# A change to a kernel

A Trainium2 kernel in Tile. Each change is traced through the code before it is run; then its result is given, and at the end why.

## The inputs

From the reference program:

~~~python
D_MODEL = 1024
BATCH = 1
SEQ = 256
DEPTH = 1
CHUNK = 64
RET_HEADS = 4
RET_HEAD_DIM = D_MODEL // 8
RET_WIDTH = RET_HEADS * RET_HEAD_DIM
POOL_WINDOWS = (2, 4, 8, 16)
POOL_GROUPS = len(POOL_WINDOWS)
POOL_GROUP_DIM = D_MODEL // 8
POOL_WIDTH = POOL_GROUPS * POOL_GROUP_DIM
MIX_WIDTH = RET_WIDTH + POOL_WIDTH
IN_WIDTH = 4 * RET_WIDTH + POOL_WIDTH
D_FF = ((8 * D_MODEL // 3 + 127) // 128) * 128
CONV_WIDTH = 3
ROPE_BASE = 10000.0
LN_EPS = 1e-5
RMS_EPS = 1e-6
DEEPNORM_ALPHA = (2.0 * DEPTH) ** 0.25
DEEPNORM_BETA = (8.0 * DEPTH) ** -0.25
Q_BLOCK = 128
HG_HEADS = 8
HG_DK = 128
HG_DV = D_MODEL // HG_HEADS
HG_KW = HG_HEADS * HG_DK
HG_VW = HG_HEADS * HG_DV
FOX_HEADS = 8
FOX_DH = 128
FOX_W = FOX_HEADS * FOX_DH
MEM_LEN = 256
MEM_HEADS = 4
MEM_DH = D_MODEL // MEM_HEADS
D_FF_2 = 2816
N_BRANCH = 2
EPS = 1e-6
IN_SPLITS = [HG_KW, HG_KW, HG_VW, HG_VW, FOX_W, FOX_W, FOX_W, FOX_HEADS, N_BRANCH * D_MODEL]
IN_COLS = sum(IN_SPLITS)
def setup_inputs(seed=0):
    out = dict(first_inputs(seed))
    for name, value in second_inputs(seed + 1).items():
        if name != "x":
            out[name + "_2"] = value
    return out
def setup_inputs(seed=0):
    import zlib
    import numpy as np
    out = dict(_drawn_inputs(seed))
    spreads = {}
    factors = {'conv_b': 8.0, 'b_gate_2': 8.0, 'ffn2_pre_g_2': 3.106, 'ffn2_post_g_2': 4.236}
    for name, (base, spread) in spreads.items():
        noise = np.random.default_rng([zlib.crc32(name.encode()), seed]).standard_normal(out[name].shape)
        drawn = base * np.exp(spread * noise) if base else spread * noise
        out[name] = __import__('jax').numpy.asarray(drawn.astype(out[name].dtype))
    for name, factor in factors.items():
        out[name] = (out[name] * factor).astype(out[name].dtype)
    return out
~~~

## The kernel

This version passes the check below. Parts that the changes do not touch are left out, as marked.

~~~python
from contextlib import ExitStack
import concourse.bass as bass
import concourse.tile as tile
from concourse import mybir
from concourse._compat import with_exitstack
F32 = mybir.dt.float32
F32R = mybir.dt.float32r
U8 = mybir.dt.uint8
AF = mybir.ActivationFunctionType
ALU = mybir.AluOpType
MULT, ADD, SUB, MIN, MAX = ALU.mult, ALU.add, ALU.subtract, ALU.min, ALU.max
D = 1024
T = 256
KD = 8
NFF = 22
LN_EPS = 1e-5
RMS_EPS = 1e-6
ALPHA = 2.0 ** 0.25
RING = 6
RAW = 6
SLOTS = 54
COLS = [
    ("pool_scale", 4), ("ln1_g", 8), ("ln1_b", 8), ("conv_w0", 22), ("conv_w1", 22), ("conv_w2", 22),
    ("conv_b", 22), ("ln2_g", 8), ("ln2_b", 8), ("f1_pre", 8), ("f1_post", 8), ("mix_pre", 8),
    ("lb0", 8), ("lb1", 8), ("hg_g", 8), ("b_gate", 16), ("mix_post", 8), ("mem_pre", 8),
    ("mem_kv", 8), ("mem_post", 8), ("f2_pre", 8), ("f2_post", 8), ("fox_b", 1),
]
COL = {}
_n = 0
for _name, _w in COLS:
    COL[_name] = _n
    _n += _w
NCOL = _n
TAB = [("fmask", 256), ("ident", 128), ("sel", 8)]
TAB1 = [("ropeC", 256), ("ropeS", 256), ("dt", 1024), ("win", 1536)]
TOFF = {}
_n = 0
for _name, _w in TAB:
    TOFF[_name] = (_n, _w)
    _n += _w
NTAB = _n
for _name, _w in TAB1:
# ... lines 43 to 45 left out
LEVELS = (0, 1, 2, 4, 8, 16)
MOFF = [0, 128, 192, 256, 320, 384, 448]
FILL1, FILL2, FILL3, FILL4 = ["k"] * 4, ["k"] * 4, ["v"] * 2, ["v"] * 2
def make_plan():
    plan = []
    cnt = {}
    def add(name, n=1):
        for _ in range(n):
            plan.append((name, cnt.setdefault(name, 0)))
            cnt[name] += 1
    def fill(kinds):
        for k in kinds:
            add("mk") if k == "k" else add("mv", 2)
# ... lines 59 to 81 left out
    add("brb", 8)
    add("gt", 8)
    add("ga", 8)
    add("bra", 8)
    add("wo2", 8)
    fill(FILL4)
    add("mq", 8)
    add("mo", 8)
    for _ in range(NFF):
        add("gate2"), add("up2")
    add("down2", NFF)
    return plan
PLAN = make_plan()
NP = len(PLAN)
class Stream:
    def __init__(self, nc, w, raw_p, ring_p):
        self.nc, self.w, self.raw_p, self.ring_p = nc, w, raw_p, ring_p
        self.raw = {}
        self.parts = {}
        self.n_dma = self.n_hi = self.n_split = self.n_take = self.n_done = 0
    def _dma(self):
        t = self.raw_p.tile([128, 1024], F32, tag="raw", name="raw")
        self.nc.sync.dma_start(out=t, in_=self.w[self.n_dma])
        self.raw[self.n_dma] = t
        self.n_dma += 1
    def _hi(self):
        self.prefetch()
        hi = self.ring_p.tile([128, 1024], F32R, tag="hi", name="whi")
        self.nc.scalar.copy(out=hi, in_=self.raw[self.n_hi])
        self.parts[self.n_hi] = hi
        self.n_hi += 1
    def _lo(self):
        i = self.n_split
        if self.n_hi <= i:
            self._hi()
        lo = self.ring_p.tile([128, 1024], F32R, tag="lo", name="wlo")
        self.nc.vector.tensor_sub(out=lo, in0=self.raw.pop(i), in1=self.parts[i])
        self.parts[i] = (self.parts[i], lo)
        self.n_split += 1
        self.prefetch()
    def prefetch(self):
        while self.n_dma < min(NP, self.n_split + RAW):
            self._dma()
    def take(self, name):
        i = self.n_take
        assert PLAN[i][0] == name, (i, PLAN[i], name)
        while self.n_split <= i:
            self._lo()
        self.n_take += 1
        return self.parts[i]
    def done(self, n=1):
        for _ in range(n):
            del self.parts[self.n_done]
            self.n_done += 1
    def pump(self, lag=1, most=None):
        if most is None:
            most = 1 if self.n_hi - self.n_take >= RING - 2 else 2
        while most and self.n_hi < min(NP, self.n_done - lag + RING):
            self._hi()
            most -= 1
        self.flush(1)
    def flush(self, keep=0):
        while self.n_split < self.n_hi - keep:
            self._lo()
@with_exitstack
def tile_model(ctx: ExitStack, tc: tile.TileContext, w, xT, memT, memt, cols, tabs, masks, wpool, wfb, outT):
    nc = tc.nc
    PE, ACT, DVE = nc.tensor, nc.scalar, nc.vector
    const = ctx.enter_context(tc.tile_pool(name="const", bufs=1))
    raw_p = ctx.enter_context(tc.tile_pool(name="raw", bufs=RAW))
    ring_p = ctx.enter_context(tc.tile_pool(name="ring", bufs=RING))
    act_p = ctx.enter_context(tc.tile_pool(name="act", bufs=SLOTS))
    t1_p = ctx.enter_context(tc.tile_pool(name="t1", bufs=10))
    sm_p = ctx.enter_context(tc.tile_pool(name="sm", bufs=8))
    acc_p = ctx.enter_context(tc.tile_pool(name="acc", bufs=5, space=bass.MemoryType.PSUM))
    att_p = ctx.enter_context(tc.tile_pool(name="att", bufs=2, space=bass.MemoryType.PSUM))
    st_p = ctx.enter_context(tc.tile_pool(name="st", bufs=1, space=bass.MemoryType.PSUM))
    ctx.enter_context(tc.manual_schedule())
    def slot(name, dt=F32, shape=(128, 2, 256)):
        return act_p.tile(list(shape), dt, tag="u2", name=name)
    def t1(name="t1", dt=F32):
        return t1_p.tile([128, 256], dt, tag="t1", name=name)
    def small(name, n=2):
        return sm_p.tile([128, n], F32, tag="sm", name=name)
    def acc():
        return acc_p.tile([128, 512], F32, tag="acc", name="acc")
    def att():
        return att_p.tile([128, 512], F32, tag="att", name="att")
    class Act:
        def __init__(self, name, n, dt=F32, lazy=True):
            self.name, self.dt, self.t = name, dt, [None] * ((n + 1) // 2)
        def __getitem__(self, k):
            if self.t[k // 2] is None:
                self.t[k // 2] = slot(f"{self.name}{k // 2}", self.dt)
            return self.t[k // 2][:, k % 2, :]
        def pair(self, k):
            self[2 * k]
            return self.t[k]
    class HL:
        def __init__(self, name, n):
            self.h, self.l = Act(name + "h", n, F32R), Act(name + "l", n, F32R)
        def __getitem__(self, k):
            return self.h[k], self.l[k]
    c_sb = const.tile([128, NCOL], F32, name="c_sb")
    tab = const.tile([128, NTAB], F32, name="tab")
    mk_sb = const.tile([128, MOFF[-1]], U8, name="mk_sb")
# ... lines 188 to 191 left out
    wfb_sb = const.tile([128, 64], F32, name="wfb_sb")
    ones = const.tile([128, 1], F32, name="ones")
    eps = const.tile([128, 4], F32, name="eps")
    dummy = const.tile([128, 1], F32, name="dummy")
    sel = const.tile([40, 8], F32R, name="sel")
    onerow = const.tile([8, 256], F32, name="onerow")
    lb = const.tile([128, 2, 8], F32, name="lb")
    a_buf = [const.tile([128, 3, 2, 128], F32, name=f"a_buf{i}") for i in range(2)]
    def col(name, i):
        return c_sb[:, COL[name] + i:COL[name] + i + 1]
    def tb(name):
        a, n = TOFF[name]
        return tab[:, a:a + n]
    ident = tb("ident")
    EPS_LN, EPS_RMS, EPS_HALF = eps[:, 0:1], eps[:, 1:2], eps[:, 2:3]
    ws = Stream(nc, w, raw_p, ring_p)
    def mm3(out, wp, ws_, xp, start, stop):
        wh, wl = ws_(wp[0]), ws_(wp[1])
        PE.matmul(out=out, lhsT=wh, rhs=xp[0], start=start, stop=False)
        PE.matmul(out=out, lhsT=wh, rhs=xp[1], start=False, stop=False)
        PE.matmul(out=out, lhsT=wl, rhs=xp[0], start=False, stop=stop)
    def mm3i(out, xp, xs, wp, ws_, start, stop):
        xh, xl = xs(xp[0]), xs(xp[1])
        wh, wl = ws_(wp[0]), ws_(wp[1])
        PE.matmul(out=out, lhsT=xh, rhs=wh, start=start, stop=False)
        PE.matmul(out=out, lhsT=xh, rhs=wl, start=False, stop=False)
        PE.matmul(out=out, lhsT=xl, rhs=wh, start=False, stop=stop)
    def ksl(k):
        return lambda t: t[:, k * 128:(k + 1) * 128]
    def tok(a):
        return slice(a * 128, (a + 1) * 128)
    def project(name, hl, ps=None):
        wp = ws.take(name)
        ps = ps if ps is not None else acc()[:, 0:256]
        for k in range(KD):
            mm3(ps, wp, ksl(k), hl[k], k == 0, k == KD - 1)
        ws.done()
        return ps
    def project_i(name, hl, before_k=None, after=None):
        ps = [acc(), acc()]
        for p in range(4):
            if before_k:
                before_k(2 * p)
                before_k(2 * p + 1)
            wp = ws.take(name)
            for kk in range(2):
# ... lines 238 to 242 left out
            if after:
                after()
            elif not before_k and p < 3:
                step()
        return ps
    def wave(names, hl, before_k=None, order=range(KD), K=KD):
        wps = [ws.take(n) for n in names]
        pss = [acc() for _ in names]
        order = list(order)
        for j, k in enumerate(order):
            if before_k:
                before_k(k)
            for wp, ps in zip(wps, pss):
                mm3(ps[:, 0:256], wp, ksl(k), hl[k], j == 0, j == K - 1)
        ws.done(len(names))
        return [ps[:, 0:256] for ps in pss]
    bg, bg2 = [], []
    def run_bg(q):
        if q:
            g = q.pop(0)
            try:
                next(g)
                q.insert(min(len(q), 1), g)
            except StopIteration:
                pass
    def tick(n=1):
        for q in (bg, bg2):
            for _ in range(n):
                run_bg(q)
    def step(n=1):
        ws.pump()
        tick(n)
    def drain_bg():
        while bg or bg2:
            tick()
    def tok_sum(st, c, parts):
        for a in range(2):
            for j, p in enumerate(parts):
                PE.matmul(out=st[:, c + a:c + a + 1], lhsT=p[:, tok(a)], rhs=ones, start=j == 0,
                          stop=j == len(parts) - 1)
    def bcast(out, v):
        for a in range(2):
            PE.matmul(out=out[:, tok(a)], lhsT=v[:, a:a + 1].to_broadcast([128, 128]), rhs=ident, start=True,
                      stop=True)
    def rstd_tok(st, c, scale, eps_ap, name, n=2):
        r = small(name, n)
        ACT.activation(out=r, in_=st[:, c:c + n], func=AF.Sqrt, scale=scale, bias=eps_ap)
        DVE.reciprocal(out=r, in_=r)
        return r
    class Presum:
        def __init__(self, n, name):
            self.s, self.first, self.pend, self.name = None, None, None, name
        def add(self, a):
            if self.first is None:
                self.first = a
                return
            if self.pend is not None:
                if self.s is None:
                    self.s = t1(self.name)
                    DVE.tensor_add(out=self.s, in0=self.first, in1=self.pend)
                else:
                    DVE.tensor_add(out=self.s, in0=self.s, in1=self.pend)
            self.pend = a
        def parts(self):
            return [self.s, self.pend]
    behind = []
    def catch_up():
        while behind:
            behind.pop(0)()
    def hilo(hl, k, src):
        ACT.copy(out=hl.h[k], in_=src)
        behind.append(lambda: DVE.tensor_sub(out=hl.l[k], in0=src, in1=hl.h[k]))
    def chain(a, b, per):
        ws.flush()
        a(0)
        for k in range(KD):
            if k + 1 < KD:
                a(k + 1)
            b(k)
            ws.flush()
            fill(per)
        fill_rest()
        fill_late()
    memhl = HL("mem", 8)
    mem_k = Act("mk", 8)
    mem_v = [[slot(f"mv{g}", shape=(128, 512)) for g in range(2)] for _ in range(0)]
    mem_vt = {}
    memR = {}
    filler = {"g": None}
    nmk = [0]
    nmv = [0]
    def fill_gen(kinds):
        late = None
        for kind in kinds:
            ps = att()
            if kind == "k":
                f = nmk[0]
                nmk[0] += 1
                wp = ws.take("mk")
                for k in range(KD):
                    mm3(ps[:, 0:256], wp, ksl(k), memhl[k], k == 0, k == KD - 1)
                    if k == 5 and late:
                        late()
                    if k < KD - 1:
                        yield
                ws.done()
                def late(ps=ps, f=f):
                    DVE.tensor_mul(out=mem_k[f], in0=ps[:, 0:256], in1=memR["bc"])
                    ws.pump()
            else:
                c = nmv[0]
                nmv[0] += 1
                wps = [ws.take("mv"), ws.take("mv")]
                mem_vt[c] = slot(f"mv{c}")
                for a in range(2):
                    for k in range(KD):
                        mm3i(ps[:, a * 256:(a + 1) * 256], memhl[k], lambda t: t[:, tok(a)], wps[k // 4],
                             lambda t: t[:, (k % 4) * 256:(k % 4 + 1) * 256], k == 0, k == KD - 1)
                        if a == 0 and k == 5 and late:
                            late()
                        if a == 0 or k < KD - 1:
                            yield
                ws.done(2)
                def late(ps=ps, vt=mem_vt[c]):
                    for b in range(2):
                        ACT.mul(vt[:, b, :], ps[:, b * 256:(b + 1) * 256], memR["tok"][:, b:b + 1])
                    ws.pump(1, 2)
            yield
        filler["late"] = late
    def fill_late():
        f = filler.pop("late", None)
        if f:
            f()
    def fill_start(kinds):
        filler["g"] = fill_gen(kinds)
    def fill(n):
        g = filler["g"]
        while g is not None and n:
            try:
                next(g)
            except StopIteration:
                filler["g"] = g = None
            n -= 1
    def fill_rest():
        fill(10 ** 6)
    x = Act("x", 8)
    for j in range(4):
        nc.scalar.dma_start(out=x.pair(j), in_=xT[:, j * 512:(j + 1) * 512])
    ws.prefetch()
    nc.gpsimd.dma_start(out=c_sb, in_=cols)
    nc.gpsimd.dma_start(out=rope_sb, in_=tabs[:, NTAB:NTAB + 512])
    for i in range(2):
        nc.gpsimd.dma_start(out=dt_sb[i], in_=tabs[:, NTAB + 512 * (i + 1):NTAB + 512 * (i + 2)])
    for i in range(3):
        nc.gpsimd.dma_start(out=win_sb[i], in_=tabs[:, NTAB + 512 * (i + 3):NTAB + 512 * (i + 4)])
    nc.gpsimd.dma_start(out=tab, in_=tabs[:, 0:NTAB])
# ... lines 399 to 405 left out
    for i in range(2):
        nc.gpsimd.memset(a_buf[i], 0.0)
    def preload(func):
        ACT.activation(out=dummy, in_=ones, func=func)
    warm = const.tile([128, 512], F32R, name="warm")
    DVE.memset(warm.bitcast(F32), 0.0)
# ... lines 412 to 415 left out
    def x_parts(k):
        if k % 2 == 0:
            j = k // 2
            ACT.copy(out=hl.h.pair(j), in_=x.pair(j))
            DVE.tensor_sub(out=hl.l.pair(j), in0=x.pair(j), in1=hl.h.pair(j))
    def after_p():
        ws.pump()
    pps = project_i("p", hl, before_k=x_parts, after=after_p)
    p_sb = [slot(f"p{a}", shape=(128, 512)) for a in range(2)]
    for a in range(2):
        ACT.copy(out=p_sb[a], in_=pps[a])
    ws.pump()
    vps = project_i("v", hl)
    v_sb = [slot(f"v{a}", shape=(128, 512)) for a in range(2)]
    for a in range(2):
        ACT.copy(out=v_sb[a], in_=vps[a])
    ws.pump()
    mixin = HL("mix", 8)
    ret = Act("ret", 4)
# ... lines 435 to 437 left out
    def rope(ps, out):
        sw = slot("sw")
        for p0, p1 in ((0, 64), (64, 0)):
            ACT.copy(out=sw[p0:p0 + 64], in_=ps[p1:p1 + 64])
        cs, sn = (rope_sb[:, i:i + 1, :].to_broadcast([128, 2, 256]) for i in range(2))
        DVE.tensor_mul(out=out, in0=ps, in1=cs)
        DVE.tensor_mul(out=sw, in0=sw, in1=sn)
        DVE.tensor_add(out=out, in0=out, in1=sw)
    def retention(h, qk):
# ... lines 447 to 451 left out
        DVE.tensor_mul(out=s[:, 0:256], in0=sc[:, 0:256], in1=dt)
        DVE.tensor_mul(out=s[:, 256:384], in0=sc[:, 256:384], in1=dt[:, 0:128])
# ... lines 454 to 457 left out
        PE.matmul(out=o[:, 128:256], lhsT=v_sb[1][:, hs], rhs=s[:, 256:384], start=False, stop=True)
        ACT.copy(out=ret[h], in_=o[:, 0:256])
        sq = t1("rsq")
        ACT.square(out=sq, in_=o[:, 0:256])
        yield
        st = st_p.tile([128, 512], F32, tag="st", name="st")
# ... lines 464 to 466 left out
        st = st_p.tile([128, 512], F32, tag="st", name="st")
        bcast(st[:, 256:512], r)
        DVE.tensor_mul(out=ret[h], in0=ret[h], in1=st[:, 256:512])
# ... lines 470 to 478 left out
    nc.gpsimd.tensor_copy(out=mk_sb, in_=mkf[:, 0:MOFF[-1]])
    nc.gpsimd.dma_start(out=wfb_sb, in_=wfb)
    def mem_prep():
        ss = small("mss", 4)
        for k in range(8):
            g = col("mem_kv", k)
            ACT.mul(memhl.h[k], mem_in[k], g)
            if k % 2:
                j = k // 2
                ACT.activation(out=mem_tok[j], in_=mem_tok[j], func=AF.Square, accum_out=ss[:, j:j + 1])
                yield
            DVE.scalar_tensor_tensor(out=memhl.l[k], in0=mem_in[k], scalar=g, in1=memhl.h[k], op0=MULT, op1=SUB)
        r = const.tile([128, 2], F32, name="memRt")
        DVE.tensor_add(out=r, in0=ss[:, 0:4:2], in1=ss[:, 1:4:2])
        ACT.activation(out=r, in_=r, func=AF.Sqrt, scale=1.0 / D, bias=EPS_RMS)
        DVE.reciprocal(out=r, in_=r)
        yield
        st = st_p.tile([128, 512], F32, tag="st", name="st")
        bcast(st[:, 256:512], r)
        rb = const.tile([128, 256], F32, name="memRb")
        ACT.copy(out=rb, in_=st[:, 256:512])
        memR["tok"], memR["bc"] = r, rb
    pooled = Act("pooled", 4)
    def pool_group(gi):
# ... lines 503 to 508 left out
        PE.matmul(out=o[:, 128:256], lhsT=p_sb[1][:, gs], rhs=wn[2], start=False, stop=True)
        ACT.copy(out=pooled[gi], in_=o[:, 0:256])
        yield
        y = att()
# ... lines 513 to 515 left out
        DVE.scalar_tensor_tensor(out=mixin.l[4 + gi], in0=y[:, 0:256], scalar=sc, in1=mixin.h[4 + gi],
                                 op0=MULT, op1=SUB)
    for gi in range(4):
        bg2.append(pool_group(gi))
    bg2.append(mem_prep())
    for h in range(4):
        qk = slot(f"qk{h}")
        ps = acc()
        for i, n in enumerate(("q", "k")):
            project(n, hl, ps[:, i * 256:(i + 1) * 256])
            if i == 0:
                step()
        rope(ps.rearrange("p (i t) -> p i t", i=2), qk)
        step()
        bg.append(retention(h, qk))
    gps = [acc(), acc()]
    for h in range(4):
        project("g", hl, gps[h // 2][:, (h % 2) * 256:(h % 2 + 1) * 256])
        step(2)
    drain_bg()
    preload(AF.Silu)
    for j in range(2):
        ACT.activation(out=sg.pair(j), in_=gps[j].rearrange("p (h t) -> p h t", h=2), func=AF.Silu)
    for j in range(2):
        DVE.tensor_mul(out=ret.pair(j), in0=ret.pair(j), in1=sg.pair(j))
        ACT.copy(out=mixin.h.pair(j), in_=ret.pair(j))
        DVE.tensor_sub(out=mixin.l.pair(j), in0=ret.pair(j), in1=mixin.h.pair(j))
    class LnSums:
        def __init__(self):
            self.z = Act("z", 8)
            self.s, self.q = Presum(8, "lns"), Presum(8, "lnq")
        def evac(self, f, ps):
            z = self.z[f]
            DVE.scalar_tensor_tensor(out=z, in0=x[f], scalar=ALPHA, in1=ps, op0=MULT, op1=ADD)
            sq = t1("lsq")
            ACT.square(out=sq, in_=z)
            self.s.add(z)
            self.q.add(sq)
        def finish(self, f1, f2):
            fill(f1)
            st = st_p.tile([128, 512], F32, tag="st", name="st")
            tok_sum(st, 0, self.s.parts())
            tok_sum(st, 2, self.q.parts())
            m = small("lnm")
            v = small("lnv")
# ... lines 561 to 564 left out
            DVE.tensor_scalar_max(out=v, in0=v, scalar1=0.0)
            ACT.activation(out=r[:, 0:2], in_=v, func=AF.Sqrt, scale=1.0, bias=EPS_LN)
            DVE.reciprocal(out=r[:, 0:2], in_=r[:, 0:2])
            DVE.scalar_tensor_tensor(out=r[:, 2:4], in0=m, scalar=-1.0, in1=r[:, 0:2], op0=MULT, op1=MULT)
            fill(f2)
            st2 = st_p.tile([128, 512], F32, tag="st", name="st")
# ... lines 571 to 573 left out
        def norm(self, k):
            z = self.z[k]
            DVE.tensor_mul(out=z, in0=z, in1=self.st[:, 0:256])
            DVE.tensor_add(out=z, in0=z, in1=self.st[:, 256:512])
        def affine(self, k, xk, g, b):
            ACT.activation(out=xk, in_=self.z[k], func=AF.Identity, scale=col(g, k), bias=col(b, k))
    ln = LnSums()
    pss = wave(["wo1"] * 4, mixin, order=[4, 5, 6, 7, 0, 1, 2, 3])
    for f in range(4):
        ln.evac(f, pss[f])
        step()
    for f in range(4, 8):
        ln.evac(f, project("wo1", mixin))
        if f < 7:
            step()
    drain_bg()
    preload(AF.Sqrt)
    fill_start(FILL1)
    ln.finish(5, 9)
    preload(AF.Silu)
    x1 = Act("x1", 8)
    hl = HL("h", 8)
    def ln1_k(k):
        ln.affine(k, x1[k], "ln1_g", "ln1_b")
        ACT.copy(out=hl.h[k], in_=x1[k])
        DVE.tensor_sub(out=hl.l[k], in0=x1[k], in1=hl.h[k])
    hid = HL("hid0", NFF)
    def conv_gate(f, pg):
        h = t1("ch")
        ACT.activation(out=h, in_=pg, func=AF.Identity, scale=col("conv_w2", f), bias=col("conv_b", f))
        catch_up()
        DVE.scalar_tensor_tensor(out=h[:, 1:256], in0=pg[:, 0:255], scalar=col("conv_w1", f), in1=h[:, 1:256],
                                 op0=MULT, op1=ADD)
        DVE.scalar_tensor_tensor(out=h[:, 2:256], in0=pg[:, 0:254], scalar=col("conv_w0", f), in1=h[:, 2:256],
                                 op0=MULT, op1=ADD)
        ACT.activation(out=h, in_=h, func=AF.Silu)
        return h
    def conv_val(f, h, pv):
        DVE.tensor_mul(out=h, in0=h, in1=pv)
        hilo(hid, f, h)
        ws.pump()
    chain(ln.norm, ln1_k, 3)
    pss = wave(["gate0", "val0"] * 2, hl)
# ... lines 617 to 623 left out
    def down(name, hid, evac):
# ... lines 625 to 627 left out
        for f in range(8):
            ps = acc()
            for k in range(NFF):
# ... lines 631 to 635 left out
                if n % 8 == 0:
                    ws.done()
                    if n < 176:
                        ws.pump()
            evac(f, ps[:, 0:256])
            if f == 1:
                preload(AF.Sqrt)
    lb_t = [small(f"lb{i}", 8) for i in range(3)]
    def lb_make():
        l0, l1 = c_sb[:, COL["lb0"]:COL["lb0"] + 8], c_sb[:, COL["lb1"]:COL["lb1"] + 8]
        m, e0, e1 = lb_t
        DVE.tensor_max(m, l0, l1)
        DVE.tensor_sub(out=e0, in0=l0, in1=m)
        DVE.tensor_sub(out=e1, in0=l1, in1=m)
        ACT.activation(out=e0, in_=e0, func=AF.Exp)
        ACT.activation(out=e1, in_=e1, func=AF.Exp)
        DVE.tensor_add(out=m, in0=e0, in1=e1)
        DVE.reciprocal(out=m, in_=m)
        DVE.tensor_mul(out=lb[:, 0, :], in0=e0, in1=m)
        DVE.tensor_scalar(out=lb[:, 1, :], in0=lb[:, 0, :], scalar1=-1.0, scalar2=1.0, op0=MULT, op1=ADD)
# ... lines 656 to 658 left out
    class Rms:
        def __init__(self, name, n=8):
            self.p = Presum(n, name)
        def add_sq(self, src):
            sq = t1("sq")
            ACT.square(out=sq, in_=src)
            self.p.add(sq)
        def stage1(self, scale=1.0 / D, e=None):
            self.st = st_p.tile([128, 512], F32, tag="st", name="st")
            tok_sum(self.st, 0, self.p.parts())
            self.r = rstd_tok(self.st, 0, scale, EPS_RMS if e is None else e, "rstd")
        def stage2(self):
            bcast(self.st[:, 256:512], self.r)
            self.bc = self.st[:, 256:512]
        def to_sbuf(self):
            b = t1_p.tile([128, 256], F32, tag="rbc", name="rbc", bufs=2)
            ACT.copy(out=b, in_=self.bc)
            self.bc = b
    class Post:
        def __init__(self):
            self.f = Act("f", 8)
            self.rms = Rms("pf")
        def evac(self, f, ps):
            ACT.copy(out=self.f[f], in_=ps)
            self.rms.add_sq(ps)
        def finish(self, half, f1, f2):
            fill(f1)
            if half:
                self.rms.stage1(4.0 / D, EPS_HALF)
            else:
                self.rms.stage1()
            fill(f2)
            self.rms.stage2()
        def apply(self, k, g):
            f = self.f[k]
            DVE.tensor_mul(out=f, in0=f, in1=self.rms.bc)
            DVE.scalar_tensor_tensor(out=x[k], in0=f, scalar=col(g, k), in1=x[k], op0=MULT, op1=ADD)
    class Pre:
        def __init__(self, g):
            self.g, self.hl, self.rms = g, HL("h", 8), Rms("px")
        def make(self, k):
            g = col(self.g, k)
            ACT.mul(self.hl.h[k], x[k], g)
            DVE.scalar_tensor_tensor(out=self.hl.l[k], in0=x[k], scalar=g, in1=self.hl.h[k], op0=MULT, op1=SUB)
            self.rms.add_sq(x[k])
        def in_wave(self, k):
            if k == 6:
                self.rms.stage1()
    def swiglu(names, pre):
        hid = HL("hid", NFF)
        gate, up, dn = names
        def gate_evac(pg):
            catch_up()
            g = t1("sw_g")
            DVE.tensor_mul(out=g, in0=pg, in1=pre.rms.bc)
            ACT.activation(out=g, in_=g, func=AF.Silu)
            return g
        def up_evac(f, g, pu):
            u = t1("sw_u")
            DVE.tensor_mul(out=u, in0=pu, in1=pre.rms.bc)
            DVE.tensor_mul(out=u, in0=u, in1=g)
            hilo(hid, f, u)
            ws.pump()
        pss = wave([gate, up] * 2, pre.hl, before_k=pre.in_wave)
        pre.rms.stage2()
        preload(AF.Silu)
        pre.rms.to_sbuf()
        pg = project(gate, pre.hl)
        for f in range(2):
            g = gate_evac(pss[2 * f])
            ws.pump(1, 1)
            up_evac(f, g, pss[2 * f + 1])
        g = gate_evac(pg)
        ws.pump()
        up_evac(2, g, project(up, pre.hl))
        for f in range(3, NFF):
            g = gate_evac(project(gate, pre.hl))
            ws.pump()
            up_evac(f, g, project(up, pre.hl))
        post = Post()
        down(dn, hid, post.evac)
# ... lines 740 to 744 left out
    def ln2_k(k):
        ln.affine(k, x2[k], "ln2_g", "ln2_b")
        pre.make(k)
# ... lines 748 to 755 left out
    oa = Act("oa", 8)
    oa_rms = Presum(8, "poa")
    i_sb = {}
    hg_done = []
    def hgrn(hp, qa, ka, fa):
        A = a_buf[hp % 2]
# ... lines 762 to 764 left out
        def odd(v, m):
            return v.rearrange("p n (j two c) -> p n j two c", two=2, c=m)[:, :, :, 1, :]
        def level_mm(m):
            n = 64 if m else 128
            s = att()[:, 0:4 * n].rearrange("p (g c) -> p g c", c=n)
            for t in range(2):
                for h in range(2):
                    q = qa[:, h:h + 1, tok(t)]
                    PE.matmul(out=s[:, 2 * t + h, :], lhsT=ka[:, h, tok(t)], rhs=odd(q, m)[:, 0] if m else q[:, 0],
                              start=True, stop=True)
            return s
        Ad = A[:, 0:2].rearrange("p t h c -> p (t h) c")
        def merge(s, m):
            li = LEVELS.index(m)
            mk = mk_sb[:, MOFF[li]:MOFF[li + 1]].unsqueeze(1).to_broadcast([128, 4, MOFF[li + 1] - MOFF[li]])
            if m == 0:
                DVE.copy_predicated(Ad, mk, s)
            else:
                DVE.copy_predicated(odd(Ad, m), mk.rearrange("p n (j c) -> p n j c", c=m),
                                    s.rearrange("p n (j c) -> p n j c", c=m))
        s = level_mm(0)
        merge(s, 0)
        DVE.tensor_mul(out=qa, in0=qa, in1=fa)
        yield
        for m in (1, 2, 4, 8, 16, 32, 64):
# ... lines 790 to 792 left out
            else:
                for j, b in enumerate(range(0, 128, 2 * m)):
                    ACT.copy(out=Ad[b:b + m, :, b + m:b + 2 * m], in_=s[b:b + m, :, j * m:(j + 1) * m])
            tv = Tm.rearrange("p (j two) -> p j two", two=2)
            qv = qa.rearrange("p h (j two m) -> p (h j) two m", two=2, m=m)
# ... lines 798 to 812 left out
        for h in range(2):
            PE.matmul(out=s[:, h * 128:(h + 1) * 128], lhsT=ka[:, h, 0:128], rhs=qa[:, h, 128:256], start=True,
                      stop=True)
        ACT.copy(out=A[:, 2], in_=s[:, 0:256].rearrange("p (h c) -> p h c", h=2))
        yield
        o = att()
# ... lines 819 to 823 left out
        ov = o.rearrange("p (h t) -> p h t", h=2)
        ACT.copy(out=oa.pair(hp), in_=ov)
        for h in range(2):
            sq = t1("osq")
            ACT.square(out=sq, in_=ov[:, h, :])
            oa_rms.add(sq)
        hg_done.append(hp)
    ips = project_i("ia", hl, after=ws.pump, before_k=pre.in_wave)
    pre.rms.stage2()
    preload(AF.Sigmoid)
    pre.rms.to_sbuf()
    def i_evac(g, ips):
        i_sb[g] = [slot(f"i{g}{a}", shape=(128, 512)) for a in range(2)]
        for a in range(2):
            ACT.mul(i_sb[g][a], ips[a], pre.rms.r[:, a:a + 1])
    hn = HL("hn", 8)
    hn_k = [0]
    def hn_make():
        if hn_k[0] == 0:
            i_evac(0, ips)
        for k in range(hn_k[0], hn_k[0] + 2):
            z = t1("hz")
            DVE.scalar_tensor_tensor(out=z, in0=x[k], scalar=col("mix_pre", k), in1=pre.rms.bc, op0=MULT, op1=MULT)
            catch_up()
            hilo(hn, k, z)
        hn_k[0] += 2
        ws.pump()
    i_evac(1, project_i("ia", hl, after=hn_make))
    catch_up()
    hl = hn
    credit = {"h": 0.0}
    def mix_step(rate=0.65):
        ws.pump()
        credit["h"] += rate
        if credit["h"] >= 1.0:
            credit["h"] -= 1.0
            run_bg(bg)
        run_bg(bg2)
    for hp in range(4):
        qa, ka, fa = slot("qa"), slot("ka"), slot("fa")
        for h in range(2):
            hd = 2 * hp + h
            ps = project("fa", hl)
            z = t1("fz")
            ACT.activation(out=z, in_=ps, func=AF.Sigmoid)
            ACT.activation(out=fa[:, h, :], in_=z, func=AF.Identity, scale=lb[:, 1, hd:hd + 1],
                           bias=lb[:, 0, hd:hd + 1])
            ACT.activation(out=ka[:, h, :], in_=fa[:, h, :], func=AF.Identity, scale=-1.0, bias=1.0)
            mix_step()
            ps = project("qa", hl)
            z = t1("qz")
            ACT.activation(out=z, in_=ps, func=AF.Sigmoid)
            DVE.tensor_mul(out=qa[:, h, :], in0=ps, in1=z)
            mix_step()
        bg.append(hgrn(hp, qa, ka, fa))
    wfb_h = const.tile([128, 64], F32R, name="wfb_h")
    wfb_l = const.tile([128, 64], F32R, name="wfb_l")
    chl = const.tile([40, 256], F32R, name="chl")
    DVE.memset(chl.bitcast(F32), 0.0)
    ACT.copy(out=wfb_h, in_=wfb_sb)
    DVE.tensor_sub(out=wfb_l, in0=wfb_sb, in1=wfb_h)
    ACT.copy(out=sel, in_=tb("sel")[0:40, :])
    fps = acc()
    for k in range(KD):
        mm3(fps[0:8, 0:256], (wfb_h, wfb_l), lambda t: t[:, k * 8:(k + 1) * 8], hl[k], k == 0, k == KD - 1)
    def fox_c():
        z, nz, e = t1("cz"), t1("cn"), t1("ce")
        z, nz, e = z[0:8, :], nz[0:8, :], e[0:8, :]
        DVE.tensor_scalar_add(out=z, in0=fps[0:8, 0:256], scalar1=c_sb[0:8, COL["fox_b"]:COL["fox_b"] + 1])
        DVE.scalar_tensor_tensor(out=nz, in0=z, scalar=-1.0, in1=z, op0=MULT, op1=MIN)
        ACT.activation(out=e, in_=nz, func=AF.Exp)
        ACT.activation(out=e, in_=e, func=AF.Ln, bias=1.0)
        yield
        DVE.scalar_tensor_tensor(out=z, in0=z, scalar=0.0, in1=e, op0=MIN, op1=SUB)
        DVE.tensor_tensor_scan(nz, onerow, z, 0.0, op0=MULT, op1=ADD)
        ACT.copy(out=chl[0:8, :], in_=nz)
        DVE.tensor_sub(out=chl[32:40, :], in0=nz, in1=chl[0:8, :])
    ob = HL("ob", 8)
    vb_sb = {}
    def fox(h, qk):
        vb = vb_sb[h // 4]
        hs = slice((h % 4) * 128, (h % 4 + 1) * 128)
# ... lines 906 to 914 left out
        DVE.tensor_tensor_reduce(out=p[:, 0:128], in0=sc[:, 0:128], in1=fm[:, 128:256], scale=1.0, scalar=3e38,
                                 op0=ADD, op1=MIN, accum_out=mn[:, 0:1])
        DVE.tensor_tensor_reduce(out=p[:, 128:384], in0=sc[:, 256:512], in1=fm, scale=1.0, scalar=3e38,
                                 op0=ADD, op1=MIN, accum_out=mn[:, 1:2])
        yield
        ACT.activation(out=p[:, 0:128], in_=p[:, 0:128], func=AF.Exp, scale=-1.0, bias=mn[:, 0:1],
                       accum_out=sm[:, 0:1])
        ACT.activation(out=p[:, 128:384], in_=p[:, 128:384], func=AF.Exp, scale=-1.0, bias=mn[:, 1:2],
                       accum_out=sm[:, 1:2])
        DVE.reciprocal(out=sm, in_=sm)
        DVE.tensor_scalar_mul(out=p[:, 0:128], in0=p[:, 0:128], scalar1=sm[:, 0:1])
        DVE.tensor_scalar_mul(out=p[:, 128:384], in0=p[:, 128:384], scalar1=sm[:, 1:2])
# ... lines 927 to 930 left out
        pT = slot("fpT", shape=(128, 512))
        ACT.copy(out=pT[:, 0:384], in_=pt[:, 0:384])
        yield
        o = att()
        PE.matmul(out=o[:, 0:256], lhsT=vb[0][:, hs], rhs=pT[:, 0:256], start=True, stop=False)
        PE.matmul(out=o[:, 128:256], lhsT=vb[1][:, hs], rhs=pT[:, 256:384], start=False, stop=True)
        ACT.copy(out=ob.h[h], in_=o[:, 0:256])
        yield
        DVE.tensor_sub(out=ob.l[h], in0=o[:, 0:256], in1=ob.h[h])
    bg2.append(fox_c())
    nscale = -1.0 / float(128) ** 0.5
    for g in range(2):
        vps = project_i("vb", hl, after=mix_step)
        vb_sb[g] = [slot(f"vb{g}{a}", shape=(128, 512)) for a in range(2)]
        for a in range(2):
            ACT.copy(out=vb_sb[g][a], in_=vps[a])
        for h in range(4 * g, 4 * g + 4):
            qkh = slot("fqk")
            ps = project("kb", hl)
            ACT.copy(out=qkh[:, 1, :], in_=ps)
            mix_step()
            ps = project("qb", hl)
            ACT.mul(qkh[:, 0, :], ps, nscale)
            mix_step()
            bg2.append(fox(h, qkh))
    gates = Act("gates", 8)
    raw = []
    for f in range(8):
        ps = project("gt", hl)
        if bg2 or raw and f < 2:
            ACT.activation(out=gates[f], in_=ps, func=AF.Identity, bias=col("b_gate", f))
            raw.append(f)
        else:
            ACT.activation(out=gates[f], in_=ps, func=AF.Sigmoid, bias=col("b_gate", f))
        mix_step()
    while bg2:
        run_bg(bg2)
    yb = Act("yb", 8)
    for f in range(8):
        ACT.copy(out=yb[f], in_=project("brb", ob))
        mix_step()
    for f in raw:
        ACT.activation(out=gates[f], in_=gates[f], func=AF.Sigmoid)
    for f in range(8):
        ps = project("gt", hl)
        z = t1("gz")
        ACT.activation(out=z, in_=ps, func=AF.Sigmoid, bias=col("b_gate", 8 + f))
        DVE.tensor_mul(out=yb[f], in0=yb[f], in1=z)
        mix_step()
    u = HL("u", 8)
    sgs = Act("sgs", 8)
    def u_make(h):
        catch_up()
        DVE.scalar_tensor_tensor(out=sgs[h], in0=oa[h], scalar=col("hg_g", h), in1=sgs[h], op0=MULT, op1=MULT)
        hilo(u, h, sgs[h])
    n_u = 0
    for h in range(8):
        ps = project("ga", hl)
        z = t1("gz")
        ACT.activation(out=z, in_=ps, func=AF.Sigmoid)
        DVE.tensor_mul(out=sgs[h], in0=ps, in1=z)
        mix_step(1.0)
        while n_u < h and n_u // 2 in hg_done and n_u < h:
            u_make(n_u)
            n_u += 1
    drain_bg()
    for h in range(n_u, 8):
        u_make(h)
    catch_up()
    y = HL("y", 8)
    orms = Rms("x")
    orms.p = oa_rms
    def y_evac(f, pa):
        DVE.tensor_mul(out=gates[f], in0=gates[f], in1=orms.bc)
        DVE.tensor_mul(out=gates[f], in0=pa, in1=gates[f])
        DVE.tensor_add(out=gates[f], in0=gates[f], in1=yb[f])
        catch_up()
        hilo(y, f, gates[f])
    def o_rms(k):
        if k == 4:
            preload(AF.Sqrt)
            orms.stage1()
        if k == 7:
            orms.stage2()
            orms.to_sbuf()
    pss = wave(["bra"] * 4, u, before_k=o_rms)
    ws.pump()
    ps4 = project("bra", u)
    for f in range(4):
        y_evac(f, pss[f])
        ws.pump(1, 1)
    y_evac(4, ps4)
    ws.pump()
    for f in range(5, 8):
        y_evac(f, project("bra", u))
        ws.pump()
    catch_up()
    preload(AF.Sqrt)
    post = Post()
    pss = wave(["wo2"] * 4, y)
    for f in range(4):
        post.evac(f, pss[f])
        ws.pump()
    for f in range(4, 8):
        post.evac(f, project("wo2", y))
        if f < 7:
            ws.pump()
    fill_start(FILL4)
    post.finish(False, 5, 5)
    pre = Pre("mem_pre")
    chain(lambda k: post.apply(k, "mix_post"), pre.make, 4)
    mq = Act("mq", 8)
    mo_in = HL("moi", 8)
    att_done = []
    def mem_att(h):
        sc = att()
        for a in range(2):
            for e in range(2):
                PE.matmul(out=sc[:, a * 256:(a + 1) * 256], lhsT=mq[2 * h + e][:, tok(a)], rhs=mem_k[2 * h + e],
                          start=e == 0, stop=e == 1)
        p = slot("mp")
        mn, sm = small("mmn"), small("msm")
        DVE.tensor_reduce(out=mn, in_=sc.rearrange("p (a s) -> p a s", a=2), axis=mybir.AxisListType.X, op=MIN)
        for a in range(2):
            ACT.activation(out=p[:, a, :], in_=sc[:, a * 256:(a + 1) * 256], func=AF.Exp, scale=-1.0,
                           bias=mn[:, a:a + 1], accum_out=sm[:, a:a + 1])
        DVE.reciprocal(out=sm, in_=sm)
# ... lines 1058 to 1064 left out
        pT = slot("mpT")
        ACT.copy(out=pT, in_=pt.rearrange("p (s t) -> p s t", s=2))
        yield
        o = att()
# ... lines 1069 to 1072 left out
        ov = o.rearrange("p (e t) -> p e t", e=2)
        ACT.copy(out=mo_in.h.pair(h), in_=ov)
        DVE.tensor_sub(out=mo_in.l.pair(h), in0=ov, in1=mo_in.h.pair(h))
        att_done.append(h)
    pss = wave(["mq"] * 4, pre.hl, before_k=pre.in_wave)
    pre.rms.stage2()
    preload(AF.Exp)
    pre.rms.to_sbuf()
    R = pre.rms.bc
    ps4 = project("mq", pre.hl)
    def mq_evac(f, ps):
        DVE.scalar_tensor_tensor(out=mq[f], in0=ps, scalar=-1.0 / 16.0, in1=R, op0=MULT, op1=MULT)
    for f in range(4):
        mq_evac(f, pss[f])
        if f % 2:
            bg.append(mem_att(f // 2))
    tick(2)
    ws.pump(1, 1)
    mq_evac(4, ps4)
    for f in range(5, 8):
        mq_evac(f, project("mq", pre.hl))
        if f % 2:
            bg.append(mem_att(f // 2))
        ws.pump()
        tick(2)
    def mo_k(k):
        if k in (2, 4, 6):
            tick(2)
        while k // 2 not in att_done:
            tick()
    post = Post()
    pss = wave(["mo"] * 4, mo_in, before_k=mo_k)
    preload(AF.Sqrt)
    for f in range(4):
        post.evac(f, pss[f])
        ws.pump()
    for f in range(4, 8):
        post.evac(f, project("mo", mo_in))
        if f < 7:
            ws.pump()
    post.finish(False, 0, 0)
    pre = Pre("f2_pre")
# ... lines 1115 to 1117 left out
    for k in range(8):
        post2.apply(k, "f2_post")
        if k % 2:
            nc.sync.dma_start(out=outT[:, (k - 1) * 256:(k + 1) * 256], in_=x.pair(k // 2))
def _tables():
    import numpy as np
    tabs = np.zeros((128, NTAB1), np.float32)
    def put(name, v):
        a, n = TOFF[name]
        tabs[:v.shape[0], a:a + n] = v
# ... lines 1128 to 1138 left out
        same = (j // 64) == (i // 64)
# ... lines 1140 to 1164 left out
def _pieces(inputs):
    import numpy as np
    def ii(a):
        K, F = a.shape
        v = a.reshape(K // 128, 128, F // 128, 128).transpose(2, 0, 1, 3).reshape(-1, 8, 128, 128)
        return v.transpose(0, 2, 1, 3).reshape(-1, 128, 1024)
    def tokens(a, n):
        K, F = a.shape
        per = 1024 // n
        v = a.reshape(K // 128 // per, per, 128, F // n, n).transpose(3, 0, 2, 1, 4)
        return v.reshape(-1, 128, 1024)
# ... lines 1176 to 1191 left out
    p["gt"] = ii(w2[:, 7 * c + 8:])
    p["bra"], p["brb"], p["wo2"] = ii(a["w_branch_a_2"][0]), ii(a["w_branch_b_2"][0]), ii(a["w_out_2"][0])
    p["mq"], p["mo"] = ii(a["w_mq_2"][0]), ii(a["w_mo_2"][0])
    wkv = a["w_mkv_2"][0]
    p["mk"], p["mv"] = ii(wkv[:, :c]), tokens(wkv[:, c:], 256)
    out = np.empty((NP, 128, 1024), np.float32)
    for i, (name, n) in enumerate(PLAN):
        out[i] = p[name][n]
    wfb = w2[:, 7 * c:7 * c + 8].reshape(8, 128, 8).transpose(1, 0, 2).reshape(128, 64)
    return out, wfb
def kernel(**inputs):
# ... lines 1203 to 1209 left out
    def feat(t):
        return t.reshape(T, 8, 128).transpose(2, 1, 0).reshape(128, 2048)
# ... lines 1212 to 1236 left out
    args = [nc.dram_tensor(k, v.shape, mybir.dt.from_np(v.dtype), kind="ExternalInput").ap() for k, v in arrays.items()]
    args.append(nc.dram_tensor("out_0_dram", (128, 2048), F32, kind="ExternalOutput").ap())
# ... lines 1239 to 1244 left out
~~~

## The check

Each version is built for the chip and then run in the instruction-level simulator with its race detector on. The run must end, and the outputs must be finite and agree with the reference within bounds. A version can fail by a data race, a semaphore race, a deadlock, NaN or inf, wrong values, a read of memory that it has not written, or a refusal by the build. The simulator fills memory that was never written with NaN and refuses most reads of bytes that still belong to an earlier tile. Tile gives a tile its slot at its first write; tiles of one tag take their slots in the order in which the code first writes them, while other ready work may be reordered; a deadlock over slots is found when the kernel is built.

## Change 1, to the kernel above

~~~diff
--- before.py
+++ after.py
@@ -16,9 +16,9 @@
 LN_EPS = 1e-5
 RMS_EPS = 1e-6
 ALPHA = 2.0 ** 0.25
-RING = 6
-RAW = 6
-SLOTS = 54
+RING = 10
+RAW = 12
+SLOTS = 46
 COLS = [
     ("pool_scale", 4), ("ln1_g", 8), ("ln1_b", 8), ("conv_w0", 22), ("conv_w1", 22), ("conv_w2", 22),
     ("conv_b", 22), ("ln2_g", 8), ("ln2_b", 8), ("f1_pre", 8), ("f1_post", 8), ("mix_pre", 8),
@@ -100,27 +100,26 @@
         self.parts = {}
         self.n_dma = self.n_hi = self.n_split = self.n_take = self.n_done = 0
     def _dma(self):
-        t = self.raw_p.tile([128, 1024], F32, tag="raw", name="raw")
-        self.nc.sync.dma_start(out=t, in_=self.w[self.n_dma])
+        t = self.raw_p.tile([128, 1024], F32R, tag="raw", name="raw")
+        self.nc.sync.dma_start(out=t.bitcast(F32), in_=self.w[self.n_dma])
         self.raw[self.n_dma] = t
         self.n_dma += 1
     def _hi(self):
         self.prefetch()
         hi = self.ring_p.tile([128, 1024], F32R, tag="hi", name="whi")
-        self.nc.scalar.copy(out=hi, in_=self.raw[self.n_hi])
+        self.nc.scalar.copy(out=hi, in_=self.raw[self.n_hi].bitcast(F32))
         self.parts[self.n_hi] = hi
         self.n_hi += 1
     def _lo(self):
         i = self.n_split
         if self.n_hi <= i:
             self._hi()
-        lo = self.ring_p.tile([128, 1024], F32R, tag="lo", name="wlo")
-        self.nc.vector.tensor_sub(out=lo, in0=self.raw.pop(i), in1=self.parts[i])
+        lo = self.raw.pop(i)
+        self.nc.vector.tensor_sub(out=lo, in0=lo.bitcast(F32), in1=self.parts[i])
         self.parts[i] = (self.parts[i], lo)
         self.n_split += 1
-        self.prefetch()
     def prefetch(self):
-        while self.n_dma < min(NP, self.n_split + RAW):
+        while self.n_dma < min(NP, self.n_done + RAW):
             self._dma()
     def take(self, name):
         i = self.n_take
@@ -133,6 +132,7 @@
         for _ in range(n):
             del self.parts[self.n_done]
             self.n_done += 1
+        self.prefetch()
     def pump(self, lag=1, most=None):
         if most is None:
             most = 1 if self.n_hi - self.n_take >= RING - 2 else 2
~~~

### Trace

1. Diff, in order.
   - `RING` 6→10, `RAW` 6→12, `SLOTS` 54→46: the `bufs` of tags "hi", "raw" and "u2".
   - `_dma`: the raw tile becomes F32R and is written through `bitcast(F32)`.
   - `_hi`: reads the raw tile through the bitcast.
   - `_lo`: tag "lo" disappears; the subtraction writes over the raw tile, which becomes `lo`. Its `prefetch()` is removed.
   - `prefetch`: the bound moves from `n_split + RAW` to `n_done + RAW`.
   - `done`: calls `prefetch()` at the end.

2. Space. A raw, hi or lo tile is 1024 × 4 = 4096 B per partition; a "u2" tile is 2048 B. Before: raw 24576 + hi 24576 + lo 24576 + u2 110592 = 184320 B. After: raw 49152 + hi 40960 + u2 94208 = 184320 B. The sums are equal, so the total is unchanged and space cannot be the refusal.

3. Does the stream stall itself? First trip: `ws.prefetch()` issues DMAs 0..11 with `n_done` = 0. DMA 12 needs `n_done` ≥ 1, and `done()` comes after the piece's matmuls in `project`, `wave` and `fill_gen`. Middle trip: with `n_done` = 100, the DMAs reach 111, and raw tile 111 reuses the slot of 99, already done. `pump` allows `n_hi` up to 109 with lag 1, so `self.raw[109]` exists. A wave takes at most four pieces beyond `n_done`. Last trip: `min(NP, ...)` stops the DMAs. The raw side closes.

4. Is the in-place subtraction sound? `tensor_sub(out=lo, in0=lo.bitcast(F32), in1=self.parts[i])` reads and writes the same 4-byte elements at the same addresses, and its other input is the hi tile. That RAW dependency on hi also places it after the ScalarE copy that read raw. An fp32 `tensor_tensor` runs at 1× by the Trainium skill's VectorE perf-mode table, so the split-half hazard of the 2-port modes does not arise. Closed.

5. Does a matmul see unrounded F32R data? The final writer of every element of `lo` is the VectorE instruction with an F32R output. An F32 memset through a bitcast into an F32R tile already occurs in `warm` and `chl`. The Trainium skill does not say how the builder checks rounding.

6. Is a DMA reusing a raw slot ordered after the matmuls? The slot's earlier tile has its matmul readers traced before `done()`, so its release depends on them. Tile generates that wait, and no race is seen.

7. Are 46 "u2" slots enough? An `Act` of n takes n/2 slots, an `HL` of n takes n. In the f1 swiglu: x2 4, `pre.hl` 8, `hid` 22, `memhl` 8, `mem_k` 4 (FILL1 and FILL2 hold eight "k") = 46. It just fits. FFN 0 has 22 + 8 + 4 + 8 + 2 = 44.

8. The mixing stage. Held throughout: x 4, `hn` 8 (`hl = hn`, read until the last `project("ga", hl)`), `memhl` 8 (FILL4 comes after wo2), `mem_k` 4, and `mem_vt` 2 if FILL3 ran before. Its call is in left-out lines, but its name and FILL4's place point to that. Sum 26. `i_sb` adds 4, giving 30. Each hp adds qa, ka, fa: 12 for four hps, so 42 if none has finished.

9. How fast does `hgrn` finish? `mix_step` spends 0.65 of a run on `bg`. The hp loop has 16 mix steps: floor(10.4) = 10 runs, 2 of them before any entry exists, so 8 real runs. `hgrn` shows a yield after level 0 and one after the `A[:, 2]` copy; the body of the seven-level loop is partly left out. One yield per level would make about ten runs each, forty in all. The `n_u // 2 in hg_done` test and the later `drain_bg()` fit generators still open in the ga phase.

10. Fox, first group. `vb_sb[0]` makes 44. fqk0 makes 45, fqk1 46. At fqk2, fox 0 holds one slot (its p, in the place of the dead qk), with fqk1 and fqk2: 47. By then 24 mix steps have given 15 − 2 = 13 runs: 3 to `hgrn` 0 alone, then five each to 0 and 1, so `hgrn` 0 stands at 8. With ten needed it has released nothing. This count leans on the unseen yields.

11. Is there a point less dependent on them? At `ACT.copy(out=yb[f], in_=project("brb", ob))` with f = 6: the 26 of step 8, `ob` 8 (all of K is read again by f = 7), `gates` 4, `yb` 4, and `oa` 4 if all four `hgrn` are complete: exactly 46. An unfinished generator instead holds three tiles plus its `i_sb` group, against one `oa` slot. With two unfinished: 26 + 8 + 4 + 4 + oa 2 + 6 + i_sb 2 = 52, within 54 but above 46. Mix steps so far: 16 + 24 + 8 + 6 = 54, so 35 − 2 = 33 runs. All four complete only if each needs about eight or fewer.

12. Does going over merely delay? The first write waits for a slot. The releases depend on later code: the rest of `hgrn`, `project("brb", ob)` for f = 7, the ga projections. Those share the in-order engine queues under `tc.manual_schedule()`. Even if ready work may move, fox and `hgrn` take "att" tiles in code order, so a blocked fox holds back the later `hgrn` tiles. At 54 the same points (47, 52) fit. The wait closes on itself.

13. Weighing. In the stream rewrite the DMA bounds, the order of the in-place subtraction and the byte total hold. The loss of eight activation slots is not covered: the FFN needs exactly 46, and the mixing stage appears to need 47 at the third fqk and about 52 at yb. The unseen yield count is a remaining doubt. The forecast is a deadlock over "u2" slots, found when the kernel is built, ahead of any numeric result.

Verdict before the run: it deadlocks (chance of passing: 14 in 100).

### Result

The version deadlocked.

~~~text
DeadlockException: Deadlock detected!
Tile vb11_7695 (needed by I-7697, InstTensorCopy from kernel.py::946) is waiting for a slot of tag 'u2' of pool 'act' (bufs=46); all of that tag's slots are held by fa_6789, fa_6943, fp_7668, fqk_7491, hnh0_6391, hnh1_6418, hnh2_6445, hnh3_6472, hnl0_6395, hnl1_6422, hnl2_6449, hnl3_6476, i00_6385, i01_6386, i10_6482, i11_6483, ka_6625, ka_6788, ka_6942, memh0_764, memh1_771, memh2_818, memh3_825, meml0_766, meml1_773, meml2_820, meml3_827, mk0_1291, mk1_1405, mk2_3713, mk3_3843, mv0_6087, mv1_6168, oa0_7573, obh0_7535, obl0_7603, qa_6624, qa_6787, qa_6941, vb00_7246, vb01_7247, vb10_7694, x20 [cut]
Tile att_7774 (needed by I-7775, InstMatmult from kernel.py::773) is waiting for a slot of tag 'att' (without tag= or offset=, a tile's tag is its name) of pool 'att' (bufs=2); all of that tag's slots are held by att_7690, att_7730.
Tile raw_7810 (needed by I-7811, InstDMACopy from kernel.py::104) is waiting for a slot of tag 'raw' (without tag= or offset=, a tile's tag is its name) of pool 'raw' (bufs=12); all of that tag's slots are held by raw_7347, raw_7388, raw_7434, raw_7475, raw_7517, raw_7562, raw_7598, raw_7617, raw_7650, raw_7685, raw_7724, raw_7768.
If the tiles on a line above must be live at the same time, raise bufs= for their tag or give some of them another tag.
  line 1239, in kernel: with _tile.TileContext(nc) as tc:
~~~

## Why change 1 failed

Another version passed the same check. Against the failing version (the hunks that bear on the fault; 10 others are left out):

~~~diff
--- before.py
+++ after.py
@@ -16,9 +16,9 @@
 LN_EPS = 1e-5
 RMS_EPS = 1e-6
 ALPHA = 2.0 ** 0.25
-RING = 10
-RAW = 12
-SLOTS = 46
+RING = 8
+RAW = 11
+SLOTS = 52
 COLS = [
     ("pool_scale", 4), ("ln1_g", 8), ("ln1_b", 8), ("conv_w0", 22), ("conv_w1", 22), ("conv_w2", 22),
     ("conv_b", 22), ("ln2_g", 8), ("ln2_b", 8), ("f1_pre", 8), ("f1_post", 8), ("mix_pre", 8),
@@ -852,13 +855,17 @@
     catch_up()
     hl = hn
     credit = {"h": 0.0}
-    def mix_step(rate=0.65):
+    def mix_step(rate=0.8):
         ws.pump()
         credit["h"] += rate
         if credit["h"] >= 1.0:
             credit["h"] -= 1.0
             run_bg(bg)
         run_bg(bg2)
+    wfb_h = const.tile([128, 64], F32R, name="wfb_h")
+    wfb_l = const.tile([128, 64], F32R, name="wfb_l")
+    ACT.copy(out=wfb_h, in_=wfb_sb)
+    DVE.tensor_sub(out=wfb_l, in0=wfb_sb, in1=wfb_h)
     for hp in range(4):
         qa, ka, fa = slot("qa"), slot("ka"), slot("fa")
         for h in range(2):
~~~

The change cuts `SLOTS = 54` to `SLOTS = 46` to pay for more weight tiles, but the mixing stage has more than 46 "u2" tiles live. The message lists them: x2 4, hn 8, mem 8, mk 4, mv 2, i 4, `qa` 3, `ka` 3, `fa` 2, `oa0` 1, `obh0` and `obl0` 2, `fp` 1, `fqk` 1, vb 3. That is 46 (the x2 entries beyond the first are cut from the text; four fit the sum). `vb11_7695`, the second copy in `ACT.copy(out=vb_sb[g][a], in_=vps[a])` at g = 1, needs the 47th. The `qa`, `ka`, `fa` and i tiles are freed only by the rest of `hgrn`, traced later. `att_7774`, a level matmul of `hgrn`, waits behind two held "att" tiles, likely read by instructions behind the blocked copy. `raw_7810` waits because its 12 tiles belong to pieces whose matmuls have not run.

The first kernel's 54 slots are eight more than these 46 holders, so `vb11` would take one and leave seven. The rule comes from the message and the code's tile lifetimes. `SLOTS = 52` gives six slots beyond these holders, enough for the blocked tile; `mix_step(rate=0.8)` retires `hgrn` sooner. Whether either alone suffices is not run. The bytes stay equal: 11 × 4096 + 8 × 4096 + 52 × 2048 = 184320.

On a chip. The build stops while the instructions are being ordered, so no program exists and nothing reaches a chip.

The trace in hindsight. The forecast was right, by the true cause. Steps 8 to 12 decided it: the base sum of 26 matches the holders, and step 12's "att" ordering matches `att_7774`. Step 10 is false in "with fqk1 and fqk2: 47", repeated in step 13 as "47 at the third fqk": the build got past every `fqk` of the first group, and the 47th tile was `vb11_7695`, by which time `hgrn` 0 had written `oa0`. The message also speaks against step 10's "it has released nothing" and step 11's "holds three tiles": two `fa` tiles stand beside three `qa` and three `ka`, so an unfinished `hgrn` gives up its `fa` before its `qa` and `ka`. Steps 9 to 11 rested on a guessed number of yields in left-out lines of `hgrn`. The 52 in step 11 was never reached, so it stays not run; the passing version has 52 slots and faster `hgrn` runs. The byte totals in step 2 recount correctly.

To carry over. When a change lowers the slot count of a shared tag to fund other buffers, list the live tiles at each stage where background generators hold theirs, including tiles written between generator steps such as `vb_sb`, and compare the peak with the new count.
